# A change to a kernel

A Trainium2 kernel in Tile. Each change is traced through the code before it is run; then its result is given, and at the end why.

## The inputs

From the reference program:

~~~python
D_MODEL = 4096
BATCH = 1
SEQ = 256
DEPTH = 1
PLE_DIM = 256
EPS = 1e-6
NEG_INF = -1e30
MLA_HEADS = 16
Q_LORA = 1024
KV_LORA = 512
QK_NOPE = 128
QK_ROPE = 64
V_HEAD = 128
MLA_WIDTH = MLA_HEADS * V_HEAD
ROPE_THETA = 10000.0
Q_BLOCK = 128
DIL_HEADS = 16
DIL_HEAD_DIM = 128
DIL_WIDTH = DIL_HEADS * DIL_HEAD_DIM
DIL_PATTERNS = ((128, 1), (512, 4), (2048, 16))
ALIBI_MAX_BIAS = 8.0
MIX_WIDTH = MLA_WIDTH + DIL_WIDTH
IN_SPLITS = (Q_LORA, KV_LORA, QK_ROPE, MLA_WIDTH, DIL_WIDTH, DIL_WIDTH, DIL_WIDTH, DIL_WIDTH)
IN_WIDTH = sum(IN_SPLITS)
kernel_name = 'hybrid_mla_dilated_encoder_layer'
_drawn_inputs = setup_inputs
def setup_inputs(seed: int = 0) -> dict:
    key = jax.random.key(seed)
    ks = jax.random.split(key, 16)
    def dense(k, shape):
        return jax.random.normal(k, shape, jnp.float32) * shape[-2] ** -0.5
    def gain(k, shape):
        return 1.0 + 0.1 * jax.random.normal(k, shape, jnp.float32)
    return {
        'x': jax.random.normal(ks[0], (BATCH, SEQ, D_MODEL), jnp.float32),
        'p': jax.random.normal(ks[1], (DEPTH, BATCH, SEQ, PLE_DIM), jnp.float32),
        'positions': jnp.broadcast_to(jnp.arange(SEQ, dtype=jnp.int32)[None, :], (BATCH, SEQ)),
        'g_mix': gain(ks[2], (DEPTH, D_MODEL)),
        'w_in': dense(ks[3], (DEPTH, D_MODEL, IN_WIDTH)),
        'g_q_latent': gain(ks[4], (DEPTH, Q_LORA)),
        'w_uq': dense(ks[5], (DEPTH, Q_LORA, MLA_HEADS * (QK_NOPE + QK_ROPE))),
        'g_kv_latent': gain(ks[6], (DEPTH, KV_LORA)),
        'w_ukv': dense(ks[7], (DEPTH, KV_LORA, MLA_HEADS * (QK_NOPE + V_HEAD))),
        'g_out_mla': gain(ks[8], (DEPTH, MLA_WIDTH)),
        'g_out_dil': gain(ks[9], (DEPTH, DIL_WIDTH)),
        'w_out': dense(ks[10], (DEPTH, MIX_WIDTH, D_MODEL)),
        'w_ple': dense(ks[11], (DEPTH, PLE_DIM, D_MODEL)),
        'g_ple': gain(ks[12], (DEPTH, D_MODEL)),
        'w_ple_gate': dense(ks[13], (DEPTH, D_MODEL, D_MODEL)),
        'g_final': gain(ks[14], (D_MODEL,)),
    }
def setup_inputs(seed=0):
    import zlib
    import numpy as np
    out = dict(_drawn_inputs(seed))
    spreads = {}
    factors = {'g_ple': 3.513}
    for name, (base, spread) in spreads.items():
        noise = np.random.default_rng([zlib.crc32(name.encode()), seed]).standard_normal(out[name].shape)
        drawn = base * np.exp(spread * noise) if base else spread * noise
        out[name] = jnp.asarray(drawn.astype(out[name].dtype))
    for name, factor in factors.items():
        out[name] = (out[name] * factor).astype(out[name].dtype)
    return out
~~~

## The kernel

This version passes the check below. Parts that the changes do not touch are left out, as marked.

~~~python
import math
from contextlib import ExitStack
import numpy as np
import concourse.bass as bass
import concourse.tile as tile
from concourse import mybir
from concourse.masks import make_identity
from concourse._compat import with_exitstack
F32 = mybir.dt.float32
F32R = mybir.dt.float32r
I32 = mybir.dt.int32
AF = mybir.ActivationFunctionType
ALU = mybir.AluOpType
AX = mybir.AxisListType
P = 128
S = 256
NT = S // P
DM = 4096
HEADS = 16
Q_LORA, KV_LORA, NOPE, ROPE, HD = 1024, 512, 128, 64, 128
# ... lines 21 to 30 left out
def constants():
# ... lines 32 to 36 left out
    both = np.stack([dist, n]).reshape(2, NT, P, S).transpose(2, 0, 1, 3)
# ... lines 38 to 41 left out
def pi_parts(n=8, bits=6):
# ... lines 43 to 45 left out
    for _ in range(n):
        e = math.floor(math.log2(rest))
        unit = Fraction(2) ** (e - bits + 1)
        part = (rest // unit) * unit
# ... lines 50 to 60 left out
    def made(self, tile_, tag, bufs=1):
# ... lines 62 to 67 left out
    def ready(self, tag, bufs=1):
# ... lines 69 to 73 left out
        lo = ap.offset % stride
        return ap.name, lo, lo + 1 + sum((n - 1) * abs(s) for s, n in list(ap.ap)[1:])
    def after(self, ap, engine, read, alone):
        name, lo, hi = self.place(ap)
# ... lines 78 to 85 left out
        name, lo, hi = self.place(ap)
# ... lines 87 to 95 left out
        at = self.free[engine]
# ... lines 97 to 158 left out
        self.ps, self.ring, self.ring_id, self.row = None, WP, None, lambda j: j
@with_exitstack
def encoder_layer(ctx: ExitStack, tc: tile.TileContext, x, p, positions, g_mix, w_in, g_q_latent, w_uq,
# ... lines 162 to 167 left out
    cp = ctx.enter_context(tc.tile_pool(name="cp", bufs=1))
    wp = ctx.enter_context(tc.tile_pool(name="wp", bufs=3))
    sp = ctx.enter_context(tc.tile_pool(name="sp", bufs=1))
    pp = ctx.enter_context(tc.tile_pool(name="pp", bufs=1, space=bass.MemoryType.PSUM))
    ctx.enter_context(tc.manual_schedule())
    names = {}
    def slot(tag, shape, dtype=F32):
        names[tag] = names.get(tag, 0) + 1
        return clock.made(sp.tile([P, *shape], dtype, tag=tag, name=f"{tag}_{names[tag]}"), tag)
    def bank(tag, shape, bufs=1):
# ... lines 178 to 183 left out
    def plain(t):
        return t.bitcast(F32)
    def split(hi, lo, src, scale=None):
        if scale is None:
            nc.scalar.activation(hi, src, AF.Copy)
            nc.vector.tensor_tensor(lo, src, plain(hi), op=ALU.subtract)
        else:
            nc.scalar.activation(hi, src, AF.Copy, scale=scale)
            nc.vector.scalar_tensor_tensor(lo, src, scale, plain(hi), op0=ALU.mult, op1=ALU.subtract)
# ... lines 193 to 204 left out
    ident = cp.tile([P, P], F32, name="ident")
# ... lines 206 to 210 left out
    def stat(n):
        lo = taken[0]
        taken[0] += n
        assert taken[0] <= 128
        return st[:, lo:lo + n]
# ... lines 216 to 219 left out
    G, at = {"mix": gT[:, :32]}, 0
# ... lines 221 to 230 left out
    def turn_gains(i, at, n):
        tag = yield from turned()
        tp = bank(tag, [2 * S])
# ... lines 234 to 253 left out
        for part in pi_parts():
# ... lines 255 to 268 left out
    def rotate(dst, src, tmp, h):
        half = ROPE // 2
        for t in range(NT):
            c = cc[:, t].unsqueeze(1).to_broadcast([P, h, ROPE])
            s1 = ss[:, t, :half].unsqueeze(1).to_broadcast([P, h, half])
            s2 = ss[:, t, half:].unsqueeze(1).to_broadcast([P, h, half])
            nc.gpsimd.tensor_tensor(dst[:, t], src[:, t], c, op=ALU.mult)
            nc.gpsimd.tensor_tensor(tmp[:, t, :, :half], src[:, t, :, half:], s1, op=ALU.mult)
            nc.gpsimd.tensor_tensor(tmp[:, t, :, half:], src[:, t, :, :half], s2, op=ALU.mult)
        nc.gpsimd.tensor_tensor(dst, dst, tmp, op=ALU.add)
    rs_a, rs_b = stat(NT), stat(NT)
    def rsqrt_mean(dst, total, n):
        w = dst.shape[1]
        a, t = rs_a[:, :w], rs_b[:, :w]
        nc.vector.tensor_scalar(a, total, 1.0 / n, EPS, op0=ALU.mult, op1=ALU.add)
        bits = dst.bitcast(I32)
        nc.vector.tensor_scalar(bits, a.bitcast(I32), 1, None, op0=ALU.logical_shift_right)
        nc.vector.tensor_scalar(bits, bits, -1.0, float(0x5F3759DF), op0=ALU.mult, op1=ALU.add)
        for _ in range(3):
            yield
            nc.vector.scalar_tensor_tensor(t, dst, -0.5, dst, op0=ALU.mult, op1=ALU.mult)
            nc.vector.tensor_tensor(t, t, a, op=ALU.mult)
            nc.vector.scalar_tensor_tensor(dst, t, 1.5, dst, op0=ALU.add, op1=ALU.mult)
    class Flags(set):
        at = {}
        def add(self, name):
            self.at[name] = clock.stage
            set.add(self, name)
    flags, urgent, waiting, running = Flags(), [], [], []
    locks = set()
    def take(*tags):
        while any(t in locks for t in tags):
            yield
        locks.update(tags)
        yield max(clock.ready(t) for t in tags)
    def give(*tags):
        locks.difference_update(tags)
# ... lines 306 to 314 left out
    def awaited(*names):
        while not all(n in flags for n in names):
            yield
        yield max(flags.at[n] for n in names)
# ... lines 319 to 321 left out
    def spawn(task, later=False):
        urgent.append(task)
        due[task] = 0.0
        if later:
            lazy.add(task)
# ... lines 327 to 359 left out
    def load_x(i):
        xs[i] = slot(f"T{i % 4}", [NT, 512])
# ... lines 362 to 366 left out
    def x_turn(b, tps):
        for k in range(2):
            for t in range(NT):
                c = (2 * (b % 2) + k) * P
                nc.tensor.transpose(tps[k][:, t * P:(t + 1) * P], xs[b // 2][:, t, c:c + P], ident)
# ... lines 372 to 374 left out
    def x_bank(b):
        tp = turn_bank([2, S])
        x_turn(b, (tp[:, 0], tp[:, 1]))
        kts = slice(2 * b, 2 * b + 2)
        at = slice(2 * b % 8, 2 * b % 8 + 2)
        split_rows(*(q[:, at] for q in xT[b // 4]), tp, G["mix"][:, kts])
        x_square(b)
        flags.add(("x", b))
    rx, rxq, rxh = stat(NT), stat(NT), stat(NT)
    def x_stats():
        tot = stat(NT)
        nc.vector.tensor_reduce(tot, sq, axis=AX.X, op=ALU.add)
        yield from rsqrt_mean(rx, tot, DM)
        nc.vector.tensor_scalar(rxq, rx, HD ** -0.5, None, op0=ALU.mult)
# ... lines 389 to 392 left out
    rq, rqs, rkv = stat(NT), stat(NT), stat(NT)
    cT = {}
    T7 = {}
    sums = stat(NT * 6).rearrange("p (c t) -> p c t", t=NT)
    C_COLS = (0, 384), (384, 384), (768, 384), (1152, 448)
    def done_a(i):
        def task(ps):
            n = C_COLS[i][1]
            while i and ("cT", i - 1) not in flags:
                yield
            if i == 0:
                cT["q"] = slot("B2", [8, S], F32R), slot("B3", [8, S], F32R)
            c = slot("T7", [NT, n])
            parts = {2: ((0, 256, 2), (256, 384, 3)), 3: ((0, 384, 4),)}.get(i, ((0, 384, i),))
            for t in range(NT):
# ... lines 408 to 410 left out
                else:
                    nc.scalar.activation(c[:, t], ps[t], AF.Copy, scale=sc)
                for lo, hi, k in parts:
                    nc.scalar.activation(ps[t][:, lo:hi], ps[t][:, lo:hi], AF.Square, scale=sc,
                                         accum_out=sums[:, k, t:t + 1])
                yield
            give(*ps.tags)
            while i > 1 and ("head", 1, HEADS // 2 - 1) not in flags:
                yield
# ... lines 420 to 432 stand in the diff
                yield
# ... lines 434 to 469 stand in the diff
    E = {"s": stat(2 * 3 * NT).rearrange("p (i a t) -> p i a t", i=2, a=3)}
    def attend(h, q_src, k_src, pe, v, y, dil):
        if dil:
            tag = yield from turned()
            tp = bank(tag, [4, P])
            for t in range(NT):
                nc.tensor.transpose(tp[:, t], q_src(t), ident)
                nc.tensor.transpose(tp[:, NT + t], k_src(t), ident)
            flags.add(("took", dil, h))
            yield
            yield from take(f"T{h % 2}")
            qk = slot(f"T{h % 2}", [2, 4 * P], F32R)
            split(qk[:, 0], qk[:, 1], tp.rearrange("p a b -> p (a b)"))
            give(tag)
# ... lines 484 to 489 left out
        yield from take(at_s)
        s = bank(at_s, [NT, S])
        for t in range(NT):
# ... lines 493 to 495 left out
            if pe is not None:
                both = pe[0][:, t * P:(t + 1) * P]
                nc.tensor.matmul(s[:, t], both, pe[1][0], start=False, stop=False)
                nc.tensor.matmul(s[:, t], both, pe[1][1], start=False, stop=True)
        flags.add(("scored", dil, h))
        if dil:
            give(f"T{h % 2}")
        yield
        i = h % 2
        yield from take(("e", i))
        e = E["t"][:, i]
        nmax, l, rl = E["s"][:, i, 0], E["s"][:, i, 1], E["s"][:, i, 2]
        if not dil:
            nc.vector.tensor_reduce(nmax, s, axis=AX.X, op=ALU.max, negate=True)
            nc.vector.tensor_tensor(nmax, nmax, rqs, op=ALU.mult)
            for t in range(NT):
                nc.scalar.activation(e[:, t], s[:, t], AF.Exp, bias=nmax[:, t:t + 1], scale=rqs[:, t:t + 1],
                                     accum_out=l[:, t:t + 1])
            give(at_s)
        else:
            flat = "p a b -> p (a b)"
            nc.vector.scalar_tensor_tensor(e.rearrange(flat), E["d"][:, 0].rearrange(flat), -SLOPES[h],
                                           s.rearrange(flat), op0=ALU.mult, op1=ALU.add)
            give(at_s)
# ... lines 520 to 524 left out
            for t in range(NT):
                nc.vector.scalar_tensor_tensor(e[:, t], e[:, t], 1.0, E["d"][:, 1, t], op0=ALU.mult,
# ... lines 527 to 538 left out
        tp = bank(tag, [NT, S])
# ... lines 540 to 573 left out
    def head_unit(name, load, product, tags, done):
        held, ps = [], []
        def step(j):
            box = []
            def get():
                box.append(clock.made(wp.tile([P, 2, Q], F32, tag="raw", name=f"raw_{name}_{j}", bufs=RAW), "raw", RAW))
                load(box[0], j)
# ... lines 581 to 622 left out
    def key_unit(i, tags):
        def load(r, j):
            nc.sync.dma_start(r, w_ukv[2 * P * j:2 * P * (j + 1), Q * i:Q * (i + 1)].rearrange("(k p) n -> p k n", p=P))
        def product(held, ps):
            for h in range(2):
                for kt in range(4):
                    w = [q[:, kt % 2, 2 * HD * h:2 * HD * h + NOPE] for q in held[kt // 2]]
                    mm(ps[0][:, h], w, [q[:, kt] for q in cT["kv"]], kt == 0, kt == 3)
                    tick()
            for t in range(NT):
                for kt in range(4):
                    w = [q[:, kt % 2].rearrange("p (h a c) -> p h a c", h=2, a=2)[:, :, 1] for q in held[kt // 2]]
                    mm(ps[1][:, t].rearrange("p (h c) -> p h c", h=2), [q[:, kt, t * P:(t + 1) * P] for q in cT["kv"]], w,
                       kt == 0, kt == 3)
                    tick()
        def done(ps):
            while i > 1 and not all(("scored", 0, 2 * i - 3 - n) in flags for n in range(2)):
                yield
            k, v = E["k"][:, i % 2], E["v"][:, i % 2]
            split(k[:, 0], k[:, 1], ps[0])
            give(tags[0])
            yield
            while i > 1 and ("head", 0, 2 * i - 3) not in flags:
                yield
            split(v[:, 0], v[:, 1], ps[1])
            give(tags[1])
            flags.add(("uk", i))
            for hh in range(2):
                h = 2 * i + hh
                waiting.append(({("uq", i), ("uk", i), ("pe", h // 8)}, attend(
                    h, E["q"][:, i % 2, :, hh], k[:, :, hh],
                    (E["pe", h // 4 % 2][:, h % 4], tuple(T7["pe"][:, j] for j in range(2))),
                    lambda kt, hh=hh: tuple(v[:, j, kt, hh * HD:(hh + 1) * HD] for j in range(2)),
# ... lines 656 to 658 left out
    def turn_steps(n, tags):
        ps = {}
        src = w_uq.rearrange("k (h c) -> k h c", c=NOPE + ROPE)
        def step(j):
            box = []
            def load():
                box.append(clock.made(wp.tile([P, 2, Q], F32, tag="raw", name=f"raw_r{n}_{j}", bufs=RAW), "raw", RAW))
# ... lines 666 to 669 left out
            def run(hi, lo):
                if j == 0:
                    for t, tag in enumerate(tags):
                        ps[t] = bank(tag, [8, ROPE])
                    locks.update(tags)
                for k in range(2):
                    kt = 2 * j + k
                    for t in range(NT):
                        mm(ps[t].rearrange("p h r -> p (h r)"), [q[:, kt, t * P:(t + 1) * P] for q in cT["q"]], (hi[:, k], lo[:, k]),
                           kt == 0, kt == 7)
                        tick()
            new = Step(load, lambda hi, lo: split(hi, lo, box[0]), run, ["latents"], 1, 12 * 0.227)
            new.banks = tags if j == 0 else ()
            new.ring, new.ring_id = HEADS_RING, "heads"
            if j == 3:
                new.after = done
            return new
        def done():
# ... lines 688 to 694 stand in the diff
                nc.vector.tensor_tensor(other[..., half:], ps[t][..., :half], turn[1], op=ALU.mult)
                give(tags[t])
                twice = slot("T1", [8, 2, ROPE])
                nc.vector.tensor_tensor(twice, *(a.unsqueeze(2).to_broadcast([P, 8, 2, ROPE]) for a in (own, other)), op=ALU.add)
                yield
                for j in range(2):
# ... lines 701 to 707 stand in the diff
                        nc.tensor.transpose(tp[:, h], twice[:, 4 * j + h].rearrange("p d r -> p (d r)"), ident)
                    yield
                    pe = E["pe", j][:, :, t * P:(t + 1) * P]
                    nc.scalar.activation(pe, tp, AF.Copy)
                    nc.vector.tensor_tensor(pe[ROPE:], tp[ROPE:], plain(pe[ROPE:]), op=ALU.subtract)
                    give(tag)
                    yield
            flags.add(("pe", n))
        return [step(j) for j in range(4)]
    us, yT = {}, {}
    ry = {0: stat(NT), 1: stat(NT)}
    def y_stats(dil):
        while not all(("head", dil, h) in flags for h in range(HEADS)):
            yield
        yield from awaited(("head", dil, HEADS - 1))
        tag = yield from turned()
        tp = bank(tag, [2 * S])
        for t in range(NT):
            nc.tensor.matmul(tp[:, t:t + 1], acc[:, t * P:(t + 1) * P], ones, start=True, stop=True)
        yield
        yield from rsqrt_mean(ry[dil], tp[:, :NT], WIDTH)
        give(tag)
        nc.vector.tensor_tensor(ry[dil], ry[dil], rxh, op=ALU.mult)
        flags.add(("ry", dil))
    def gate_rest(dil, c, u):
        while ("ry", dil) not in flags or (c and ("turned", dil, c - 1) not in flags):
            yield
        yield from awaited(("ry", dil))
        for t in range(NT):
            nc.scalar.activation(u[:, t], u[:, t], AF.Copy, scale=ry[dil][:, t:t + 1])
        yield
        for b in range(2):
            w = u[:, :, S * b:S * (b + 1)]
            tag = yield from turned()
            tp = bank(tag, [2, S])
            for k in range(2):
                for t in range(NT):
                    nc.tensor.transpose(tp[:, k, t * P:(t + 1) * P], w[:, t, k * P:(k + 1) * P], ident)
# ... lines 746 to 748 left out
            for k in range(2):
# ... lines 750 to 752 left out
                nc.vector.scalar_tensor_tensor(y, y, g, by_token(tp[:, k]), op0=ALU.mult, op1=ALU.mult)
            give(tag)
        flags.add(("gated", dil, c))
    QUARTERS = (0, 0, "M2"), (1, 1, "X"), (0, 1, "M3"), (1, 0, "M4")
    def gate_mid(tags, blk, after=()):
        def task():
            while not all(f in flags for f in after):
# ... lines 760 to 762 left out
            else:
                both = slot(tags[0], [2, NT, Q])
                e = [both[:, 0], both[:, 1]]
            blk.e, ps = e, blk.ps
            nc.scalar.activation(e[0][:, 0], ps["M1"], AF.Copy)
# ... lines 768 to 791 left out
    Y_TAGS = "Ah0", "Al0", "B5", "Ah1", "Ah2", "Al2", "B1", "B0"
    def split_y(cs):
        for c in cs:
# ... lines 795 to 798 left out
            both = slot(Y_TAGS[c], [2, 4, S], F32R)
            yT[c] = [both[:, 0], both[:, 1]]
            for b in range(2):
                yield
                hi, lo = (q[:, 2 * b:2 * b + 2] for q in yT[c])
                if c > 3:
                    at = 4 * (c % 2) + 2 * b
                    split(hi, lo, ya[(c - 4) // 2][:, at:at + 2])
                else:
                    src = D["q", c // 2][c % 2][:, :, S * b:S * (b + 1)].rearrange("p t (h c) -> p h t c", h=2)
                    split(*(q.rearrange("p h (t c) -> p h t c", t=NT) for q in (hi, lo)), src)
            flags.add(("yT", c))
    D = {}
    D_TAGS = {("q", 0): ("B5",), ("k", 0): ("B7a", "B7b"), ("v", 0): ("B0",),
              ("q", 1): ("B6",), ("k", 1): ("B4",), ("v", 1): ("B1",)}
    def d_cols(key, h):
        return D[key, h // 8][h // 4 % 2][:, :, h % 4 * HD:(h % 4 + 1) * HD]
    def yb_rows(h):
        return d_cols("q", h)
    def d_mid(key, blk):
        def task():
# ... lines 820 to 822 left out
            else:
                both = slot(tags[0], [2, NT, 512])
                d = [both[:, 0], both[:, 1]]
            D[key] = d
            if key == ("v", 1):
                E["d"] = slot("T5", [2, NT, S])
                nc.gpsimd.dma_start(E["d"], c_dist)
            ps = blk.ps
            yield from awaited("rx")
            sc = [(rxq if key[0] == "q" else rx)[:, t:t + 1] for t in range(NT)]
            def add(h, t, m, old):
                nc.vector.scalar_tensor_tensor(d[h][:, t], ps[m], sc[t], old, op0=ALU.mult, op1=ALU.add)
            for t in range(NT):
                nc.scalar.activation(d[0][:, t], ps["M1"], AF.Copy, scale=sc[t])
# ... lines 837 to 844 left out
    def d_done(key, blk):
        def task():
# ... lines 847 to 850 left out
            if key == ("v", 1):
                E["t"] = slot("T4", [2, NT, S])
                for h in range(HEADS):
                    waiting.append((set(), attend(
                        h, lambda t, h=h: d_cols("q", h)[:, t], lambda t, h=h: d_cols("k", h)[:, t], None,
                        d_cols("v", h), yb_rows(h), True), 5.4 + 2.7 * (h % 2)))
                spawn(y_stats(1))
            yield
        return task
    x1 = {}
    ss1, ss2 = (stat(NT * n).rearrange("p (t c) -> p t c", t=NT) for n in (8, 9))
    x1T = {}
    r1h, r2 = stat(NT), stat(NT)
# ... lines 864 to 873 stand in the diff
        if isinstance(tag, tuple):
            x1T[c] = [slot(b, [4, S], F32R) for b in tag]
        else:
            both = slot(tag, [2, 4, S], F32R)
            x1T[c] = [both[:, 0], both[:, 1]]
        return x1T[c]
    def x1_turn(c):
        while c == 7 and ("x1_sums", FAST - 1) not in flags:
            yield
        hi, lo = x1_piece(c)
        for b in range(2):
            tag = yield from turned()
            tp = bank(tag, [2, S])
            for k in range(2):
                for t in range(NT):
                    col = (2 * b + k) * P
                    nc.tensor.transpose(tp[:, k, t * P:(t + 1) * P], x1[c][:, t, col:col + P], ident)
            yield
            kts = slice(4 * c + 2 * b, 4 * c + 2 * b + 2)
            split_rows(hi[:, 2 * b:2 * b + 2], lo[:, 2 * b:2 * b + 2], tp, G["ple"][:, kts])
            give(tag)
        flags.add(("x1T", c))
        if c == 7:
            tot = stat(NT)
            nc.vector.tensor_reduce(tot, ss1, axis=AX.X, op=ALU.add)
            yield from rsqrt_mean(r1h, tot, DM)
            nc.vector.tensor_scalar(r1h, r1h, 0.5, None, op0=ALU.mult)
# ... lines 901 to 908 stand in the diff
            yield
        return task
    def done_o(c):
        def task(ps):
            for t in range(NT):
                nc.vector.tensor_tensor(x1[c][:, t], ps[t], x1[c][:, t], op=ALU.add)
                nc.scalar.activation(junk, x1[c][:, t], AF.Square, accum_out=ss1[:, t, c:c + 1])
            give(*ps.tags)
            yield
            yield from x1_turn(c)
        return task
    class Step:
        banks, holds = (), ()
        def __init__(self, load, split, run, needs=(), frees=0, time=2.73):
            self.load, self.split, self.run, self.needs, self.frees, self.after = load, split, run, needs, frees, None
            self.hold = 0
            self.time = time
            self.ring, self.ring_id = WP, None
    Q = 512
    class Block:
        NAMES = "M2", "X", "M3", "M4", "M1", "M5", "M6", "M7"
        def __init__(self, w, lhs, sums, name, order, needs, tags, tmp, ring):
            self.w, self.lhs, self.sums, self.name, self.needs, self.tmp = w, lhs, sums, name, needs, tmp
            self.ring, self.tags = ring, dict(zip(self.NAMES, tags))
# ... lines 933 to 935 left out
            for m in self.NAMES:
                self.left[m] = {"M2": 32 - n, "X": 32 - 2 * n, "M3": 32 - n, "M4": 32 - n}.get(m, n)
        def step(self, which, *args):
            new = Step(*args)
            new.holds = self.holds if which == "M1" else ()
            new.banks = [self.tags[m] for m in which.split()]
# ... lines 942 to 951 left out
            r = clock.made(wp.tile([P, 2, Q], F32, tag="raw", name=f"raw_{kt}", bufs=RAW), "raw", RAW)
            nc.sync.dma_start(r.rearrange("p a b -> p (a b)"), self.w[kt * P:(kt + 1) * P, :])
            return r
        def plain_step(self, kt):
# ... lines 956 to 963 left out
            def both(hi, lo):
                if kt in self.front:
                    self.front.pop(kt)()
                    for h in range(2):
                        split(hi[:, h], lo[:, h], box[0][:, h])
                else:
                    split(hi, lo, box[0])
            return [self.step("M2 X M3 M4", lambda: box.append(self.load(kt)), both, run, self.needs(kt), 1)]
        def fast_steps(self, j):
            r, T = [], []
            (A11, A21), (A12, A22) = [[lambda k=k, t=t: tuple(q[:, t * P:(t + 1) * P] for q in self.lhs(k))
                                       for t in range(NT)] for k in (2 * j, 2 * j + 1)]
            S = lambda n: (lambda: self.sums[j][n])
            def sub(dst, a, b):
                nc.vector.tensor_tensor(dst, a, b, op=ALU.subtract)
            def split1(hi, lo):
                if isinstance(self.tmp, tuple):
                    T.extend(slot(b, [2, Q]) for b in self.tmp)
                else:
                    both = slot(self.tmp, [4, Q])
                    T.extend((both[:, :2], both[:, 2:]))
                sub(T[0][:, 0], r[0][:, 1], r[0][:, 0])
                sub(T[0][:, 1], r[0][:, 1], r[1][:, 1])
                split(hi[:, 0], lo[:, 0], r[0][:, 0])
            def split2(hi, lo):
                nc.scalar.activation(hi, r[1], AF.Copy)
                sub(T[1][:, 0], r[1][:, 1], T[0][:, 0])
                sub(T[1][:, 1], r[1][:, 0], T[1][:, 0])
                nc.vector.tensor_tensor(lo, r[1], plain(hi), op=ALU.subtract)
# ... lines 993 to 999 left out
            return [
                self.step("M1", tuple(lambda k=k: r.append(self.load(k)) for k in (2 * j, 2 * j + 1)), split1, run(("M1", A11)), needs, 1, 0.69),
                self.step("M2 M3", None, split2, run(("M2", A12), ("M3", S(3))), needs, 1, 1.37),
                self.step("M5 M7", None, lambda hi, lo: split(hi, lo, T[0]), run(("M5", S(0)), ("M7", S(2))), more, 0, 1.37),
                self.step("M6 M4", None, lambda hi, lo: split(hi, lo, T[1]), run(("M6", S(1)), ("M4", A22)), more, 0, 1.37),
            ]
    def add_sums(n, pair, dst, tmp, name, out, free=lambda j: True):
        def task():
            def two(op, d, a, b):
                nc.vector.tensor_tensor(d, a, b, op=op)
            if isinstance(tmp, tuple):
                w = [slot(b, [8, P]) for b in tmp]
            else:
                both = slot(tmp, [2, 8, P])
                w = [both[:, 0], both[:, 1]]
            for j in range(n):
                while not free(j):
                    yield
                a, u = w[j % len(w)][:, :4], w[j % len(w)][:, 4:]
                hi, lo = (q.rearrange("p k (t c) -> p (k t) c", t=NT) for q in pair(j))
                two(ALU.add, a, plain(hi), plain(lo))
                two(ALU.add, u[:, 0], a[:, 1], a[:, 3])
                two(ALU.subtract, u[:, 1], u[:, 0], a[:, 0])
                two(ALU.subtract, u[:, 2], a[:, 1], a[:, 0])
                two(ALU.subtract, u[:, 3], a[:, 2], u[:, 1])
                yield
                d = dst(j)
                split(d[:, 0], d[:, 1], u)
                out[j] = [(d[:, 0, i], d[:, 1, i]) for i in range(4)]
                flags.add((name, j))
                yield
        return task()
    y_s, zy = {}, {}
# ... lines 1033 to 1046 stand in the diff
            x11, x21, x12, x22 = (x1[2 * k + h][:, t] for h in range(2) for t in range(NT))
            def add(d, a, b):
                nc.vector.tensor_tensor(d, a, b, op=ALU.add)
            nc.scalar.activation(u, ps["M1"], AF.Copy)
            add(x11, x11, ps["M1"])
            add(u, u, ps["M6"])
            add(x12, x12, ps["M5"])
            add(x12, x12, u)
            yield
            add(u, u, ps["M7"])
# ... lines 1057 to 1061 left out
    def out_done(k, blk):
        def task():
            quarters = ((0, 0, "M2"), (1, 1, "X"), (0, 1, "M3"), (1, 0, "M4"))
            for t, h, m in quarters:
                xc = x1[2 * k + h][:, t]
# ... lines 1067 to 1069 left out
            for h in range(2):
                for t in range(NT):
                    c = 2 * k + h
                    nc.scalar.activation(junk, x1[c][:, t], AF.Square, accum_out=ss1[:, t, c:c + 1])
                yield from turns_[h]
        return task
    pT, ple, gF, U = [], {}, [], []
    part2 = [stat(1) for _ in range(NT)]
# ... lines 1078 to 1080 left out
    def z_dst(j):
# ... lines 1082 to 1085 left out
        elif j % 2:
            both = slot(("Al0", "B5", "Ah1")[j // 2], [2, 2, 4, P], F32R)
            zs[j], zs[j + 1] = both[:, 0], both[:, 1]
# ... lines 1089 to 1092 left out
    def x1_sums():
        return add_sums(FAST, lambda j: [q[:, 2 * (j % 2):2 * (j % 2) + 2] for q in x1T[j // 2]], z_dst, "B3",
                        "x1_sums", x1_s)
    def load_g(i):
        gF.append(slot(("Al0", "B5")[i], [2048]))
        nc.gpsimd.dma_start(gF[i], g_final[2048 * i:2048 * (i + 1)].unsqueeze(0).to_broadcast([P, 2048]))
# ... lines 1099 to 1105 left out
                box.append(clock.made(wp.tile([P, 2, Q], F32, tag="raw", name=f"raw_e{kt}", bufs=RAW), "raw", RAW))
# ... lines 1107 to 1154 left out
    def load_p():
# ... lines 1156 to 1162 left out
        tp = bank(tag, [2, S])
# ... lines 1164 to 1182 left out
        lo, n = blocks[c]
# ... lines 1184 to 1244 left out
    steps = []
    def add(ch, lo=0, hi=None):
        steps.extend((ch, j) for j in range(lo, ch.nk // ch.per if hi is None else hi))
# ... lines 1248 to 1267 left out
        for at in extra:
# ... lines 1269 to 1288 left out
    def hook(at, f):
        hooks.setdefault(at, []).append(f)
# ... lines 1291 to 1294 left out
    X_BANKS = "m0", "m1", "m2", "m3", "s", "o", "t0", "t1"
    Y_BANKS = "s", "o", "t0", "t1", "m0", "m1", "m2", "m3"
# ... lines 1297 to 1302 left out
    def xz_dst(j):
        if j > 3:
            return slot(f"T{j - 4}", [2, 4, P], F32R)
        if j % 2 == 0:
            both = slot(("B2", "B3")[j // 2], [2, 2, 4, P], F32R)
            z[j], z[j + 1] = both[:, 0], both[:, 1]
        return z[j]
    def x_sums():
        return add_sums(max(FAST_QKV), x_pair, xz_dst, "B1", "x_sums", x_s,
                        lambda j: ("x", j if j < 4 else 7) in flags)
    def x_sums2():
        while not all(("head", 1, h) in flags for h in range(HEADS)):
            yield
        yield from add_sums(max(FAST_G), x_pair, lambda j: slot(f"T{j}", [2, 4, P], F32R), "B1", "x_sums2", x_s2)
    allowed = {}
    def allow(blk, tag, when):
        allowed[tag, blk] = when
    hook(6, lambda: [*turn_gains(1, 32, n_rows)])
    hook(8, lambda: spawn(x_sums(), True))
    hook(17, lambda: spawn(x_stats()))
    hook(24, lambda: spawn(rotary_tables()))
    for n, key in enumerate((key, i) for i in range(2) for key in "qkv"):
        off = {"q": OFF_Q, "k": OFF_K, "v": OFF_V}[key[0]] + 1024 * key[1]
        order = spread(FAST_QKV[n], LEAD_QKV[n], (2, 2, 2, 2, 2, 5)[n])
        blk = Block(w_in[:, off:off + 1024], lhs_x, x_s, "x_sums", order, lambda kt: (), (X_BANKS, Y_BANKS)[n % 2],
                    ("T5", "T6"), WP + ["B4", "B6", "B0", "B1", ("T4", "T7")])
        blk.late = n == 0
        start = len(steps)
        mid_step = lay(blk, order, d_mid(key, blk), d_done(key, blk))
        if n == 0:
            opening = blk
            for x_ in steps[:16]:
                x_.ring = WP
        for at, tag in ((2, "B0"), (3, "B6"), (4, "B4"), (5, "B1")):
            allow(blk, tag, lambda i, at=at, n=n, tag=tag, end=mid_step: (n < at or n == at and i < end) and (
                tag != "B1" or ("x_sums", max(FAST_QKV) - 1) in flags))
        allow(blk, ("T4", "T7"), lambda i: "rotary" in flags)
    hook(len(steps) - 1, only("t0", "t1"))
    for i, (lo, n) in enumerate(C_COLS):
        add(Chunk(cols(w_in, lo, n), 32, n, lhs_x, (("m2", "m3"), ("m0", "m1"))[i % 2], done_a(i)))
    hook(len(steps) - 8, lambda: spawn(x_sums2(), True))
    for n, (dil, half) in enumerate(((1, 0), (1, 1), (0, 0), (0, 1))):
        hook(len(steps), only(*(("t0", "t1"), ("m2", "m3"))[n % 2]))
        order = spread(FAST_G[n], LEAD_G[n], 4)
        blk = Block(cols(w_in, (OFF_GA, OFF_GB)[dil] + 1024 * half, 1024), lhs_x, x_s2, "x_sums2", order, lambda kt: (),
                    (X_BANKS, Y_BANKS)[n % 2], "B1", WP + ["B4"])
        blk.key = "gate", n
        blk.holds = [("x_sums2", max(FAST_G) - 1)] if n == 0 else ()
        blk.fast_needs = [("head", 1, h) for h in range(HEADS)]
        blk.turn_needs = ["latents", *(("gated", 1, c) for c in range(min(4, 2 * n)))]
        mid_step = lay(blk, order, gate_mid((("B7a", "B7b"), ("B4",))[n % 2], blk, [("gated", 1, c) for c in range(2 * n - 2)]),
                       gate_done(dil, 2 * half, blk, lambda: [slot("Q0", [Q]), junk]))
        allow(blk, "B4", lambda i, n=n, end=mid_step: ("head", 1, HEADS - 1) in flags and (
            n == 0 or i < end and (n == 1 or ("gated", 1, 3) in flags)))
    hook(len(steps), only("t0", "t1"))
# ... lines 1358 to 1365 stand in the diff
        around[:] = around[n:] + got
        return got
    for i in range(8):
        steps.extend(query_unit(i, *next_banks(1)))
        if i in (0, 4):
            steps.extend(turn_steps(i // 4, next_banks(2)))
# ... lines 1372 to 1378 stand in the diff
                     lambda kt: lhs_y(kt + 16 * (1 - rows)), banks, done, lambda j: [("yT", j // 2 + 4 * (1 - rows))])
    for c in (6, 7):
        hook(len(steps) + 4, lambda c=c: spawn(load_res(c)))
        add(half_chunk(c, 1, ("m0", "m1") if c == 6 else ("m2", "m3"), half_o(c)))
    for k in range(WIDE_O):
        if k:
            hook(len(steps), only(*(("m2", "m3"), ("t0", "t1"))[k - 1]))
        for h in range(2):
# ... lines 1387 to 1393 stand in the diff
            blk.fast_needs = [("gated", 0, c) for c in range(4)]
            blk.holds = blk.fast_needs
        else:
            blk.turn_needs = [("x1T", 2 * k - 2), ("x1T", 2 * k - 1)]
        lay(blk, order, out_mid(k, blk), out_done(k, blk))
        end = len(steps) - 1
        if k == 0:
            for tag in ("Ah3", "Al3"):
                allow(blk, tag, lambda i, end=end: ("yT", 7) in flags and i < end)
            allow(blk, ("B7a", "B7b"), lambda i: ("gated", 0, 1) in flags)
        elif k == 1:
            allow(blk, ("B7a", "B7b"), lambda i, end=end: i < end)
    for c in (6, 7):
        hook(len(steps), only("t0", "t1"))
        if c == 6:
            hook(len(steps), lambda: spawn(x1_sums()))
        else:
            hook(len(steps) + 3, lambda: spawn(load_p()))
        add(half_chunk(c, 0, ("s", "o") if c == 6 else ("m0", "m1"), done_o(c)))
    out_end = len(steps)
    kept = [("B1",), ("Al2",), ("B0",), ("Ah2",), ("Ah1",)]
# ... lines 1415 to 1418 left out
    for k in range(WIDE):
# ... lines 1420 to 1422 left out
        for tag in ("Al2", "B0"):
            allow(blk, tag, lambda i: ran[0] >= out_end - 1)
# ... lines 1425 to 1427 left out
    wide_end = len(steps)
    hook(wide_end + 2, lambda: (load_g(0), load_g(1), spawn(late_gains(), True)))
    tail_banks = {6: (("m0", "m1"), ("t0", "t1")), 7: (("m2", "o"), ("s", "m3")), 8: (("m0", "m1"), ("t0", "t1"))}
    for c, (lo, n) in enumerate(blocks):
# ... lines 1432 to 1448 left out
    def room():
        c, now = converted[0], ran[0] + 1
        if c >= len(steps):
            return 1e9
        need = max(clock.free["pe"], step_end[0]) + sum(steps[k].time for k in range(now + 1, c))
# ... lines 1454 to 1456 left out
    raw, halves = {}, {}
    RAW, AHEAD, START, MARGIN = 4, 2, 20, 4.0
    class Old(Step):
# ... lines 1460 to 1470 left out
            raw[i] = clock.made(wp.tile([P, ch.per, ch.n], F32, tag="raw", name=f"raw{i}", bufs=RAW), "raw", RAW)
# ... lines 1472 to 1475 left out
        def halves(self):
# ... lines 1477 to 1479 left out
            if ch.keep and j < len(kept):
                if len(kept[j]) == 2:
                    return tuple(slot(b, [ch.per, ch.n], F32R) for b in kept[j])
                both = slot(kept[j][0], [2, ch.per, ch.n], F32R)
                return both[:, 0], both[:, 1]
            return None
        def split(self, hi, lo):
            ch, i = self.ch, self.i
            if ch.keep and not ch.keep[1]:
                return
            split(hi, lo, raw.pop(i))
            if ch.keep:
                ch.keep[0].append((hi, lo))
# ... lines 1493 to 1506 left out
    steps = [Old(i, *x) if isinstance(x, tuple) else x for i, x in enumerate(steps)]
    RING = 3
    users = {}
    def tiles(i, st):
# ... lines 1511 to 1521 left out
            return tuple(clock.made(wp.tile([P, *shape], F32R, tag=q, name=f"{q}{i}", bufs=RING), q, RING) for q in ("hi", "lo"))
        if isinstance(tag, tuple):
            return tuple(slot(q, shape, F32R) for q in tag)
        both = slot(tag, [2, *shape], F32R)
        return both[:, 0], both[:, 1]
    ran, step_end, ROOM = [-1], [0.0], 2.5
    fetched, held, converted = [0], [0], [0]
# ... lines 1529 to 1546 left out
        if not all(f in flags for f in st.holds):
# ... lines 1548 to 1551 left out
        hi, lo = got
# ... lines 1553 to 1605 left out
        while not all(f in flags for f in step.needs) or any(b in locks for b in step.banks) or i not in halves:
# ... lines 1607 to 1620 left out
    while urgent or running or waiting:
# ... lines 1622 to 1637 left out
~~~

## The check

Each version is built for the chip and then run in the instruction-level simulator with its race detector on. The run must end, and the outputs must be finite and agree with the reference within bounds. A version can fail by a data race, a semaphore race, a deadlock, NaN or inf, wrong values, a read of memory that it has not written, or a refusal by the build. The simulator fills memory that was never written with NaN and refuses most reads of bytes that still belong to an earlier tile. Tile gives a tile its slot at its first write; tiles of one tag take their slots in the order in which the code first writes them, while other ready work may be reordered; a deadlock over slots is found when the kernel is built. The race detector takes semaphore waits and drains, with what follows from them, as order. Queue order serves between TensorE's matmuls and transposes, except in the row-tile case below; on another engine it does not order a compute instruction's write after an earlier compute instruction's read, whatever the distance. It also counts as data races, when nothing orders them, two engines on one PSUM bank and 32-partition quadrant, reads included; two matmuls from different row tiles of one tiling mode into one bank and quadrant; and two Pool instructions in which different Q7 cores both read or both write the same 16 partitions, the cores being counted from each operand's start partition. A wait on an engine's compute instruction covers its earlier compute instructions. Most reads of SBUF or PSUM bytes last written under another tensor's name are refused, padding included.

## Change 1, to the kernel above

~~~diff
--- before.py
+++ after.py
@@ -420,13 +420,32 @@
             if i == 2:
                 kv = slot("B0", [2, 4, S], F32R)
                 cT["kv"] = kv[:, 0], kv[:, 1]
+                T7["held"] = slot("B7a", [8, HD])
+                for t in range(NT):
+                    nc.scalar.activation(T7["held"][:, t], c[:, t, 256:384], AF.Copy)
+            held = T7.get("held")
+            if i == 3:
+                kpe, rk = held[:, 2:6].rearrange("p a (d r) -> p a d r", d=2), slot("B7b", [NT, 2, ROPE])
+                for t in range(NT):
+                    for d in range(2):
+                        nc.gpsimd.tensor_copy(kpe[:, t, d], c[:, t, 384:448])
+                rotate(rk, kpe[:, :NT], kpe[:, NT:], 2)
+                tot = stat(2 * NT).rearrange("p (a t) -> p a t", a=2)
+                nc.vector.tensor_tensor(tot[:, 1], sums[:, 3], sums[:, 4], op=ALU.add)
+                yield from rsqrt_mean(rkv, tot[:, 1], KV_LORA)
+                for t in range(NT):
+                    nc.scalar.activation(c[:, t, :384], c[:, t, :384], AF.Copy, scale=rkv[:, t:t + 1])
+                    nc.vector.tensor_scalar(held[:, t], held[:, t], rkv[:, t:t + 1], None, op0=ALU.mult)
+                yield
+            def block(t, k):
+                return held[:, t] if k < 0 else c[:, t, k * P:(k + 1) * P]
             for lo, key, o, m in {0: ((0, "q", 0, 2), (2, "q", 2, 1)), 1: ((0, "q", 3, 2), (2, "q", 5, 1)),
-                                  2: ((0, "q", 6, 2), (2, "kv", 0, 1)), 3: ((0, "kv", 1, 2), (2, "kv", 3, 1))}[i]:
+                                  2: ((0, "q", 6, 2),), 3: ((-1, "kv", 0, 2), (1, "kv", 2, 2))}[i]:
                 tag = yield from turned()
                 tp = bank(tag, [2, S])
                 for k in range(m):
                     for t in range(NT):
-                        nc.tensor.transpose(tp[:, k, t * P:(t + 1) * P], c[:, t, (lo + k) * P:(lo + k + 1) * P], ident)
+                        nc.tensor.transpose(tp[:, k, t * P:(t + 1) * P], block(t, lo + k), ident)
                 yield
                 split_rows(*(q[:, o:o + m] for q in cT[key]), tp[:, :m], G[key][:, o:o + m])
                 give(tag)
@@ -434,36 +453,19 @@
             flags.add(("cT", i))
             if i < 3:
                 return
-            kpe, rk = slot("B7a", [2, NT, 2, ROPE]), slot("B7b", [NT, 2, ROPE])
-            for t in range(NT):
-                for d in range(2):
-                    nc.gpsimd.tensor_copy(kpe[:, 1, t, d], c[:, t, 384:448])
-            rotate(rk, kpe[:, 1], kpe[:, 0], 2)
-            tot = stat(2 * NT).rearrange("p (a t) -> p a t", a=2)
             nc.vector.tensor_tensor(tot[:, 0], sums[:, 0], sums[:, 1], op=ALU.add)
             nc.vector.tensor_tensor(tot[:, 0], tot[:, 0], sums[:, 2], op=ALU.add)
-            nc.vector.tensor_tensor(tot[:, 1], sums[:, 3], sums[:, 4], op=ALU.add)
             yield from rsqrt_mean(rq, tot[:, 0], Q_LORA)
             nc.vector.tensor_scalar(rqs, rq, (NOPE + ROPE) ** -0.5, None, op0=ALU.mult)
-            yield from rsqrt_mean(rkv, tot[:, 1], KV_LORA)
             pe = slot("T7", [2, S], F32R)
             T7["pe"] = pe
             tag = yield from turned()
             tp = bank(tag, [2, S])
             for t in range(NT):
                 nc.tensor.transpose(tp[:, 0, t * P:(t + 1) * P], rk[:, t].rearrange("p d r -> p (d r)"), ident)
-                nc.tensor.transpose(tp[:, 1, t * P:(t + 1) * P], rkv[:, t:t + 1].to_broadcast([P, P]), ident)
             yield
             split(pe[:, 0], pe[:, 1], tp[:, 0])
-            for k in (0, 2):
-                w = slot("B7a", [2, S])
-                hi, lo = (q[:, k:k + 2] for q in cT["kv"])
-                nc.vector.tensor_tensor(w, plain(hi), plain(lo), op=ALU.add)
-                nc.vector.tensor_tensor(w, w, tp[:, 1].unsqueeze(1).to_broadcast([P, 2, S]), op=ALU.mult)
-                if k:
-                    give(tag)
-                yield
-                split(hi, lo, w)
+            give(tag)
             flags.add("latents")
         return task
     ya = [None, None]
@@ -688,7 +690,7 @@
             half = ROPE // 2
             for t in range(NT):
                 turn = [a[:, t].unsqueeze(1).to_broadcast([P, 8, a.shape[-1]]) for a in (ss[:, :, :half], ss[:, :, half:], cc)]
-                part = slot("T0", [2, 8, ROPE])
+                part = slot("T6", [2, 8, ROPE])
                 own, other = part[:, 0], part[:, 1]
                 nc.vector.tensor_tensor(own, ps[t], turn[2], op=ALU.mult)
                 nc.vector.tensor_tensor(other[..., :half], ps[t][..., half:], turn[0], op=ALU.mult)
@@ -701,7 +703,7 @@
                     while n and not all(("scored", 0, 4 * j + m) in flags for m in range(4)):
                         yield
                     if t == 0:
-                        E["pe", j] = slot(f"T{5 + j}", [4, S], F32R)
+                        E["pe", j] = slot(("T5", "T0")[j], [4, S], F32R)
                     tag = yield from turned()
                     tp = bank(tag, [4, P])
                     for h in range(4):
@@ -864,10 +866,12 @@
     def lhs_y(kt):
         return tuple(q[:, kt % 4] for q in yT[kt // 4])
     def load_res(c):
-        while not all(("head", 0, h) in flags for h in range(HEADS)):
+        before = {6: ("pe", 1), 7: ("scored", 0, HEADS - 1)}.get(c)
+        while not (before in flags if before else all(("head", 0, h) in flags for h in range(HEADS))):
             yield
         x1[c] = slot(f"T{c}", [NT, 512])
         nc.gpsimd.dma_start(x1[c], x[:, 512 * c:512 * (c + 1)].rearrange("(t p) k -> p t k", p=P))
+        flags.add(("res", c))
     X1_TAGS = "Ah3", "Al3", ("B7a", "B7b"), "B4", "B6", "Al1", "B2", "B3"
     def x1_piece(c):
         tag = X1_TAGS[c]
@@ -901,8 +905,7 @@
             flags.add("r1")
     def half_o(c):
         def task(ps):
-            while c not in x1:
-                yield
+            yield from awaited(("res", c))
             for t in range(NT):
                 nc.vector.tensor_tensor(x1[c][:, t], ps[t], x1[c][:, t], op=ALU.add)
             give(*ps.tags)
@@ -1033,14 +1036,14 @@
     WIDE_O = 3
     def zy_dst(j):
         if j % 2 == 0:
-            both = slot(("B6", "Al1", "B2")[j // 2], [2, 2, 4, P], F32R)
+            both = slot(("B6", "B2", "Al1")[j // 2], [2, 2, 4, P], F32R)
             zy[j], zy[j + 1] = both[:, 0], both[:, 1]
         return zy[j]
     def y_sums():
-        while not {("yT", 3), ("uq", 7)} <= flags:
-            yield
-        yield from add_sums(6, lambda j: [q[:, 2 * (j % 2):2 * (j % 2) + 2] for q in yT[j // 2]], zy_dst, "B3",
-                            "y_sums", y_s)
+        while not {("yT", 3), ("pe", 1)} <= flags:
+            yield
+        yield from add_sums(6, lambda j: [q[:, 2 * (j % 2):2 * (j % 2) + 2] for q in yT[j // 2]], zy_dst, ("T1",),
+                            "y_sums", y_s, lambda j: j < 2 or (("uq", 7) if j < 4 else "ring over") in flags)
     def out_mid(k, blk):
         def task():
             ps, u = blk.ps, slot("Q0", [Q])
@@ -1358,8 +1361,8 @@
     hook(len(steps), lambda: flags.add("x dead"))
     hook(len(steps) + 1, lambda: spawn(split_y(range(4)), True))
     hook(len(steps) + 2, lambda: spawn(y_sums(), True))
-    for tag in ("Ah1", "Al1"):
-        allow("heads", tag, lambda i, end=len(steps) + 32: "x dead" in flags and i < end)
+    for tag, n in (("Ah1", 32), ("Al1", 40)):
+        allow("heads", tag, lambda i, end=len(steps) + n: "x dead" in flags and i < end)
     around = [f"m{i}" for i in range(4)]
     def next_banks(n):
         got = around[:n]
@@ -1372,7 +1375,7 @@
         steps.extend(key_unit(i, next_banks(2)))
         if i == 5:
             hook(len(steps), lambda: flags.add("spare"))
-    hook(len(steps), lambda: spawn(y_stats(0)))
+    hook(len(steps), lambda: (flags.add("ring over"), spawn(y_stats(0))))
     hook(len(steps), lambda: spawn(split_y(range(4, 8))))
     def half_chunk(c, rows, banks, done):
         return Chunk(w_out[2048 * rows:2048 * (rows + 1), 512 * c:512 * (c + 1)], 16, 512,
@@ -1387,7 +1390,7 @@
             hook(len(steps) + 8 + h, lambda c=2 * k + h: spawn(load_res(c)))
         order = spread(FAST_O[k], LEAD_O[k], 4)
         blk = Block(w_out[:, 1024 * k:1024 * (k + 1)], lhs_y, y_s, "y_sums", order, lambda kt: [("yT", kt // 4)],
-                    (X_BANKS, Y_BANKS)[k % 2], "B4" if k < 2 else "B2",
+                    (X_BANKS, Y_BANKS)[k % 2], "B4" if k < 2 else "Al1",
                     WP + (["Ah3", "Al3", ("B7a", "B7b")], [("B7a", "B7b")], ["B3"])[k])
         blk.row = lambda kt: (kt + 16) % 32
         if k == 0:
~~~

### Trace

1. The diff, in order.
- `done_a`: chunk 2 copies kv columns 0..127 into `held` (B7a). Chunk 3 puts the rope copies into `held` rows 2 and 3 and `rk` into B7b, computes `rkv` early, scales c and `held`, then transposes into `cT["kv"]` (B0). The later rescaling in B7a and the `rkv` transposes go.
- `turn_steps.done`: `part` goes from T0 to T6, and `E["pe", 1]` from T6 to T0.
- `load_res`: c=6 waits on `("pe", 1)`, c=7 on `("scored", 0, 15)`; flag `("res", c)` is added, and `half_o` awaits it.
- `zy_dst`: B2 and Al1 swap. `y_sums` starts at `("pe", 1)`, uses T1 as temporary, and is gated per j.
- The heads ring keeps Al1 for 40 steps instead of 32. A flag "ring over" is added. The k=2 block's temporary moves from B2 to Al1.

2. Column arithmetic in `done_a`. Chunk 2 covers 768..1151, so columns 256..383 of c are kv 0..127; chunk 3 covers kv 128..511 in c 0..383 and rope in 384..447. `held` is [8,128] fp32, 4096 bytes, the size of a [2,512] tile that B7a already carries. For i=3 the first entry is `(-1, "kv", 0, 2)`: k=0 gives block -1, which is `held[:, t]`; k=1 gives c 0..127. The second, `(1, "kv", 2, 2)`, gives c 128..383. Destinations kv 0,1 and 2,3 match gains `G["kv"][:, o:o + m]`. For i=2 only q 6,7 is left. For i=0, `T7.get("held")` is None and no negative lo occurs. All four kv blocks are written.

3. Are any `held` bytes read unwritten? Rows 0,1 come from ScalarE in chunk 2. `kpe = held[:, 2:6]` becomes [P,4,2,64]; rows 2,3 get both d copies from Pool, and rows 4,5 are the `tmp` of `rotate`, written in both halves before the add. Rows 6,7 are never read. All Pool operands are SBUF and start at partition 0, so each core stays on its own partitions, and the dependencies are tracked through the tile. `rk` is wholly written by `dst[:, t]`.

4. Scaling. `rsqrt_mean(rkv, tot[:, 1], KV_LORA)` uses sums 3 (chunk 2's kv part) plus 4 (chunk 3), both accumulated before it. Is the rope part scaled by mistake? ScalarE scales `c[:, t, :384]` only, while Pool copied 384..447; disjoint. VectorE scales `held[:, t]` for t=0,1 only, not rows 2..5. The scale precedes the transposes, and the gains follow per feature. The product is the same as the old post-scaling. `tot[:, 0]` is filled after the return for i<3, and `tot` exists for i=3. The later bank writes and reads only `tp[:, 0]`, and `give(tag)` follows the split.

5. Does `held` meet another B7a tenant? Earlier: dilated k heads 0..7 sit in B7a/B7b; `while i > 1 and ("head", 1, HEADS // 2 - 1) not in flags` is printed ahead of the slot. Later: `gate_mid` for n=0 takes B7a, B7b. The old code held B7a until the end of `done_a(3)`; the new last use, at the kv transposes, is earlier. Only the span from chunk 2 to chunk 3 is new, and no printed B7a user lies in it. The first write of B0 for kv moves to chunk 3; the other printed B0 users are the qkv ring (n=2), v heads 0..7, and `yT[7]`, which comes much later.

6. `rs_a` and `rs_b` are shared by all `rsqrt_mean` calls, which yield between iterations. Can `y_stats(1)` interleave with the moved `rkv` call? It needs all 16 dilated heads; `done_a(3)` already had two such calls in the old version in nearly the same window. The pacing lines are left out, so no collision is shown, and a residue of risk stays.

7. T0/T6 exchange. Both carry [2,512] fp32 tiles through `load_x` and `load_res`; `part` is 2·8·64·4 = 4096 bytes and [4,256] is 4096. Order for n=0: T6 part, T5, T0, then T6 part again; no overlap of live tiles. For n=1, T0 is rebuilt only after `scored` of heads 4..7. T0's dilated user `qk` is locked to dil heads, all over before the gate blocks' fast steps. `load_res(0)` still waits for all MLA heads, so `E["pe", 1]` is dead by then.

8. `load_res(6)`: T6's last `part` is read before `flags.add(("pe", n))` with n=1, so the DMA's slot is free. `load_res(7)`: T7 holds `pe`, read by each head's score matmuls, emitted before `("scored", dil, h)`. Might head 14 score after head 15? Both join `waiting` in order 14, 15, but the pick and `at_s` are left out. In-order issue is the plain reading; an inversion is not shown. The actual DMA-after-matmul order comes from the tile dependency. `half_o` awaiting `("res", c)` sees the flag after the DMA is issued, and no bank needed by a score is m0..m3 by print.

9. `y_sums` temporaries. `("T1",)` gives one [8,128] tile, 4096 bytes, and `w[j % 1]` is legal. T1's `twice` is dead at `("pe", 1)`. A later T1 user is `load_res(1)`, spawned 9 steps into k=0, after the two half chunks. Does it overtake j=4,5? Those need "ring over", hooked before the half chunks, some 25 steps earlier (two chunks of 8 if `per` is 2). `load_res(1)` checks heads and not the sums, so the closing order is by schedule; the margin is wide, though `y_sums` is spawned lazy.

10. Destinations. j=0,1: B6, whose q heads 8..15 are read by `split_y` for c=2,3 before `("yT", 3)`, which the start requires. j=2,3: B2, the hi half of `cT["q"]`, last read by the query units, guarded by `("uq", 7)`; the rope steps are earlier, guarded by `("pe", 1)`. j=4,5: Al1. Count of ring steps: key units have 2, rope turns 4 each; if query units have 2, units 0..5 make 24+8 = 32, agreeing with "spare" and the old 32, and all eight make 40. So `i < end` covers precisely the heads, and "ring over" is hooked at the first step after. Step 39's weights are converted and issued before then. Sizes are 8192 bytes for each.

11. k=2's temporary moves with zy[4], zy[5]: formerly B2 held them and was the temporary, now Al1. Blocks 0 and 1 read all they need before; k=2 never needed j≥4 in the passing pairing, because its temporary already replaced that pair. zy[2], zy[3] in B2 live to k=2; `x1T[6]` takes B2 after half chunk 6, `x1T[5]` takes Al1 in `out_done` of k=2. Both come after the last fast step.

12. Gating deadlock? "ring over" depends only on the step sequence through the key units, which do not need `y_sums`; the k=0 fast steps come later. The lambda parses as `(flag) in flags`. The hook returns a tuple, as another hook also does.

13. Weighing: no printed line breaks a lifetime or an operand rule. The riskiest new access is the DMA into T7 on `("scored", 0, 15)`, closed by that flag's place after the score matmuls and the order of `waiting`; next is T1 between `y_sums` and `load_res(1)`. The forecast is a pass, with a deadlock over slots as the likeliest alternative.

Verdict before the run: it passes the check (chance of passing: 77 in 100).

### Result

The version passed the check.

## Why change 1 passed

A near version deadlocked:

~~~text
DeadlockException: Deadlock detected!
Tile B2_4_12819 (needed by I-12820, InstTensorTensor from kernel.py::144) is waiting for a slot of tag 'B2' of pool 'sp' (bufs=1); all of that tag's slots are held by B2_3_10880.
Tile raw_30_12824 (needed by I-12825, InstDMACopy from kernel.py::144) is waiting for a slot of tag 'raw' of pool 'wp' (bufs=4); all of that tag's slots are held by raw_16_12754, raw_17_12756, raw_28_12774, raw_29_12796.
Tile t0_62_12877 (needed by I-12878, InstMatmult from kernel.py::144) is waiting for a slot of tag 't0' of pool 'pp' (bufs=1); all of that tag's slots are held by t0_61_12829.
[cut]
~~~

From that version to this one:

~~~diff
--- before.py
+++ after.py
@@ -1391,5 +1391,5 @@
         order = spread(FAST_O[k], LEAD_O[k], 4)
         blk = Block(w_out[:, 1024 * k:1024 * (k + 1)], lhs_y, y_s, "y_sums", order, lambda kt: [("yT", kt // 4)],
-                    (X_BANKS, Y_BANKS)[k % 2], "B4" if k < 2 else "B2",
+                    (X_BANKS, Y_BANKS)[k % 2], "B4" if k < 2 else "Al1",
                     WP + (["Ah3", "Al3", ("B7a", "B7b")], [("B7a", "B7b")], ["B3"])[k])
         blk.row = lambda kt: (kt + 16) % 32
~~~

The easiest place to break is the temporary of the third output block. `zy_dst` now takes tags `("B6", "B2", "Al1")[j // 2]`, so sums 2 and 3 live in B2 and sums 4 and 5 in Al1. The block with k = 2 allocates its temporary in `split1` by `slot(self.tmp, [4, Q])`, while `S = lambda n: (lambda: self.sums[j][n])` reads the sums in the same fast steps. The line that keeps it right is `"B4" if k < 2 else "Al1"`.

The near version differs only there and says "B2". Counting the printed B2 tiles (x sums, `cT["q"]`, y sums, temporary) makes B2_3 the tile of sums 2 and 3, and B2_4 the temporary. The message has B2_4, needed by an InstTensorTensor (likely the first `sub` in `split1`), waiting for B2_3. Some later fast step of that block still reads B2_3, so neither moves. The raw and t0 waits are likely consequences.

Al1 is safe because its pair is not read in that block: FAST_O is left out, but the kernel before the change already put sums 4 and 5 and this temporary in one tag, B2. The deciding rule, one slot per tag held until its tile is released, comes from the message.

On a chip. No chip run of this version is shown, and a pass in the simulator leaves that open.

The trace in hindsight. The forecast was right. Step 11 decided it: it saw that the temporary must follow sums 4 and 5 while sums 2 and 3 live on in B2. Step 13 then named T7 and T1 as the riskiest, not this pairing.

Step 5 is false: "the other printed B0 users are the qkv ring (n=2), v heads 0..7, and `yT[7]`". The `allow` for B0 admits n < 2 as well as n = 2, and `kept` and the wide blocks' `("Al2", "B0")` also name B0. Step 7 is false in a detail: `load_x` takes `T{i % 4}`, so only T0 to T3, and of the two printed loads T6 is written only by `load_res`.

Step 8 rested on unseen `at_s` and task picking; steps 6, 9 and 10 on left-out pacing, `per` and query-unit steps. The pass settles the doubts on `rsqrt_mean`, T7 and T1 for this schedule.

To carry over. When a change swaps which single-slot tags hold precomputed operands, check every temporary of those tags: a consumer must not first write its temporary in a tag whose current tile it still has to read behind work that needs the temporary.
